# A change to a kernel

A Trainium2 kernel in raw Bass. Each change is traced through the code before it is run; then its result is given, and at the end why.

## The inputs

From the reference program:

~~~python
D_MODEL = 1024
BATCH = 1
SEQ = 256
DEPTH = 1
CHUNK = 64
D_PLE = 256
D_FF = 2816
D_CONV = 512
CONV_WIDTH = 31
N_HEADS_GLA = 4
D_GLA_K = 256
D_GLA_V = 512
HEAD_K = D_GLA_K // N_HEADS_GLA
HEAD_V = D_GLA_V // N_HEADS_GLA
GATE_RANK = 16
GATE_TAU = 16.0
D_MIX = D_CONV + D_GLA_V
D_IN = 2 * D_CONV + 2 * D_GLA_K + 2 * D_GLA_V + GATE_RANK
EPS = 1e-6
SPLIT_POINTS = (
    D_CONV,
    2 * D_CONV,
    2 * D_CONV + D_GLA_K,
    2 * D_CONV + 2 * D_GLA_K,
    2 * D_CONV + 2 * D_GLA_K + D_GLA_V,
    2 * D_CONV + 2 * D_GLA_K + 2 * D_GLA_V,
)
DEPTH_2 = 2
N_MIXERS = 2
N_A_LAYERS = (DEPTH_2 + 1) // 2
N_B_LAYERS = DEPTH_2 // 2
DA_HEADS = 8
DA_HEAD_DIM = 64
DA_V_DIM = 2 * DA_HEAD_DIM
Q_BLOCK = 128
REL_BUCKETS = 32
REL_MAX_EXACT = REL_BUCKETS // 2
REL_MAX_DIST = 128
SGU_CHUNK = 128
SGU_WIDTH = D_MODEL
SGU_GROUPS = 8
SGU_GROUP_DIM = SGU_WIDTH // SGU_GROUPS
N_MOD = 9
NEG_INF = -1e30
_drawn_inputs = setup_inputs
def setup_inputs(seed=0):
    out = dict(first_inputs(seed))
    for name, value in second_inputs(seed + 1).items():
        if name != "x":
            out[name + "_2"] = value
    return out
def setup_inputs(seed=0):
    import zlib
    import numpy as np
    out = dict(_drawn_inputs(seed))
    spreads = {}
    factors = {'conv_b': 3.447,
     'conv_ln_g': 2.671,
     'conv_ln_b': 7.12,
     'gate_b': 4.303,
     'gla_norm': 3.338,
     'ffn2_norm': 3.454,
     'ple_norm': 7.244,
     'ln_ffn1_2': 2.74,
     'ln_ffn2_2': 2.715,
     'attn_q_norm_2': 4.396,
     'attn_k_norm_2': 4.265,
     'attn_lq1_2': 64.0,
     'attn_lk1_2': 4.642,
     'attn_lq2_2': 48.104,
     'attn_subln_2': 12.989,
     'sgu_ln_g_2': 3.65,
     'sgu_ln_b_2': 25.606,
     'sgu_b_s_2': 2.712,
     'attn_lk2_2': 8.0}
    for name, (base, spread) in spreads.items():
        noise = np.random.default_rng([zlib.crc32(name.encode()), seed]).standard_normal(out[name].shape)
        drawn = base * np.exp(spread * noise) if base else spread * noise
        out[name] = __import__('jax').numpy.asarray(drawn.astype(out[name].dtype))
    for name, factor in factors.items():
        out[name] = (out[name] * factor).astype(out[name].dtype)
    return out
~~~

## The kernel

This version passes the check below. Parts that the changes do not touch are left out, as marked.

~~~python
from contextlib import ExitStack
import numpy as np
import concourse.bass as bass
from concourse import mybir
ALU = mybir.AluOpType
ACT = mybir.ActivationFunctionType
F32 = mybir.dt.float32
F32R = mybir.dt.float32r
I32 = mybir.dt.int32
AX_X = mybir.AxisListType.X
P = 128
T = 256
D = 1024
KT = D // P
# ... lines 15 to 17 left out
SLOTS = 3
CH = KT * NC
EPS = 1e-6
CONV = 31
CT = 4
HG = 4
CHUNK = 64
HA = 8
# ... lines 26 to 31 stand in the diff
TINY = 1e-36
ADA_W = 512
ADA_FFN = 9 * D // ADA_W // 2
ADA_PER = KT - 1
GATED = 2 * STEPS
# ... lines 37 to 39 left out
STAGES = [("ffn", FFN_CHUNKS), ("mix", 14), ("ffn", FFN_CHUNKS), ("ple", 5), ("renorm", 0),
          ("ffn", FFN_CHUNKS), ("attn", 16), ("ffn", FFN_CHUNKS), ("renorm", 0),
          ("ffn", FFN_CHUNKS), ("sgu", 12), ("ffn", FFN_CHUNKS), ("renorm", 0)]
BASE = [sum(c for _, c in STAGES[:n]) for n in range(len(STAGES))]
# ... lines 44 to 60 left out
def width(c):
    for n, (kind, count) in enumerate(STAGES):
        if kind == "ffn" and BASE[n] <= c < BASE[n] + count:
            return rows_of(c - BASE[n]) * NC
    return CH
ADA_STEPS = {a: 3 if a % 2 else 2 if a in (8, 14, 20) else 1 for a in range(3, GATED)}
ADA_STEPS.update({23: 4, 24: 3, 26: 4, 27: 3, 29: 4, 30: 3})
_slots = [a for a in sorted(ADA_STEPS) for _ in range(ADA_STEPS[a])]
# ... lines 69 to 74 stand in the diff
                  ("ln_out_2", 16), ("ln_ffn1_2", 16), ("ln_mix_2", 16), ("ln_ffn2_2", 16),
                  ("conv_b", 4), ("conv_ln_g", 4), ("conv_ln_b", 4), ("gla_norm", 4), ("conv_w", 4 * CONV),
# ... lines 77 to 82 left out
SKEW = 384
def two_blocks(nc, a, out):
    with ExitStack() as ctx:
        def sb(name, shape, dt=F32):
            return ctx.enter_context(nc.sbuf_tensor(name, shape, dt))
        def sem(name):
            return ctx.enter_context(nc.semaphore(name))
        raw = sb("raw", [P, SLOTS, CH])
# ... lines 91 to 96 stand in the diff
        ada = sb("ada", [P, 2, 4 * ADA_W])
        ada_acc = [sb(f"ada_acc{i}", [P, ADA_W]) for i in range(2)]
# ... lines 99 to 105 left out
        ones_c = sb("ones_c", [P, P])
        ones_v = sb("ones_v", [P, P])
        ones_1 = sb("ones_1", [P, P])
        eps_col = sb("eps_col", [P, 1])
# ... lines 110 to 131 left out
        cs_hi = sb("cs_hi", [P, KT, T], F32R)
        cs_lo = sb("cs_lo", [P, KT, T], F32R)
# ... lines 134 to 147 stand in the diff
        w_glr = carve(KT * 16).rearrange("p (k n) -> p k n", k=KT)
        top[0] = 0
        conv_y = carve(CT * T).rearrange("p (c t) -> p c t", c=CT)
        q_s, k_s, log_a, e_pos, e_neg, k_exp = (carve(2 * T) for _ in range(6))
        ke_t = carve(2 * T).rearrange("p (a n) -> p a n", a=2)
# ... lines 153 to 159 stand in the diff
        ada_flat = ada[:, :, :].rearrange("p a n -> p (a n)")
        q_dec, k_neg, q_neg, k_pos, k_end = (ada_flat[:, i * 2 * T:(i + 1) * 2 * T] for i in range(5))
        silu_r = ada_flat[:, 10 * T:14 * T].rearrange("p (c t) -> p c t", c=4)
        top[0] = KEPT
        bias_t = carve(HA * SKEW).rearrange("p (h j) -> p h j", h=HA)
        top[0] = 0
        q_raw, k_raw, qk_sq, q_n, k_n = (carve(2 * T) for _ in range(5))
        va = carve(2 * T).rearrange("p (a n) -> p a n", a=2)
        logit = [carve(2 * SKEW).rearrange("p (c j) -> p c j", c=2) for _ in range(2)]
        attn = carve(SKEW)
# ... lines 170 to 185 left out
        v_sum, v_mean, v_var, v_rt, v_rstd = (carve(2) for _ in range(5))
        banks8 = ctx.enter_context(nc.psum_tensor("banks8", [P, 8, 2 * T], F32))
        bank = [banks8[:, i, :] for i in (0, 1, 2, 3, 4, 6, 5, 7)]
        GATE_UP_AT, DOWN_AT = (4, 6, 2), (6, 0, 4, 2)
# ... lines 190 to 193 left out
        skew = nc.dram_tensor("skew_scratch", [HA, P, SKEW], F32).ap()
        raw_in = [sem(f"raw_in{i}") for i in range(SLOTS)]
# ... lines 196 to 201 stand in the diff
        xhi_ready, xs_ready, sq_added = sem("xhi_ready"), sem("xs_ready"), sem("sq_added")
        u_read, u_scaled = sem("u_read"), sem("u_scaled")
        silu_done, gu_ready, guhi_ready, gulo_ready = (sem(s) for s in ("silu_done", "gu_ready", "guhi_ready", "gulo_ready"))
        tile_done, side_added = sem("tile_done"), sem("side_added")
        ada_in = [sem("ada_in0"), sem("ada_in1")]
        gate_copied, gate_summed, up_copied, up_summed = \
            (sem(s) for s in ("gate_copied", "gate_summed", "up_copied", "up_summed"))
        ada_first, ada_step, ada_summed, ada_stored = (sem(s) for s in ("ada_first", "ada_step", "ada_summed", "ada_stored"))
        sq_folded, plain_added = sem("sq_folded"), sem("plain_added")
        cs_t, cs_hi_ready, cs_ready = sem("cs_t"), sem("cs_hi_ready"), sem("cs_ready")
        cols_in, consts_in = sem("cols_in"), sem("consts_in")
        memsets, dve_chain = sem("memsets"), sem("dve_chain")
        out_done = sem("out_done")
        S = {}
        def ev(name):
            if name not in S:
                S[name] = sem(name)
            return S[name]
        block = ctx.enter_context(nc.Block())
        def col(name, i=0):
            at = COLS[name][0] + i
            return cols[:, at:at + 1]
        def modc(layer, m, k, n=1):
            return mod[:, layer, 8 * m + k:8 * m + k + n]
        def norm_cols(n):
            plain = {0: "ffn1_norm", 1: "mix_norm", 2: "ffn2_norm", 3: "ple_norm", 4: "final_norm"}
            if n in plain:
                return (lambda k: col(plain[n], k)), None
            if n in (8, 12):
                return (lambda k: col("ln_out_2", 8 * (n // 12) + k)), None
            layer, j = (0, n - 5) if n < 8 else (1, n - 9)
            if JOINT[n]:
# ... lines 234 to 239 stand in the diff
        def shifts(n):
            return norm_cols(n)[1](0, KT).unsqueeze(2).to_broadcast([P, KT, 2])
# ... lines 242 to 263 left out
        def _(sp):
            def load(c, src):
                s = c % SLOTS
                if c == 0:
                    for g in range(4):
                        sp.dma_start(quarter(g, raw).rearrange("p (k n) -> p k n", k=2), src[:, 2 * g:2 * g + 2, :])\
# ... lines 270 to 276 stand in the diff
                return w[:, at:at + NC].rearrange("(k p) n -> p k n", p=P)
            def over_f(w, at):
                return w[at:at + NC, :].rearrange("(j p) n -> p j n", p=P)
            def load_ada(f, b, half):
                done = b + ADA_FFN * f
                if done:
                    sp.wait_ge(ada_step, ADA_PER * (done - 1) + (ADA_PER if half else 3))
                at = (b + f % 2 * ADA_FFN) * ADA_W
                src = a["ada_w_2"][f // 2, half * 512:(half + 1) * 512, at:at + ADA_W]
                sp.dma_start(ada[:, half, :].rearrange("p (k n) -> p k n", k=4),
                             src.rearrange("(k p) n -> p k n", p=P)).then_inc(ada_in[half], 16)
# ... lines 288 to 294 left out
            def ffn(n):
                gate, up, down = ffn_weights(n)
                f, c0 = FFN_NO[n], BASE[n]
                for i in range(FFN_CHUNKS):
                    if i < GATED:
                        load(c0 + i, over_k((gate, up)[i % 2], i // 2 * NC))
                    else:
                        pair, part = divmod(i - GATED, 3)
# ... lines 303 to 307 left out
                    if i == 4:
                        if f:
                            sp.wait_ge(x_ready, 8 * (n - JOINT[n]))
# ... lines 311 to 317 left out
            for i in range(X_PARTS):
                k = slice(i * KT // X_PARTS, (i + 1) * KT // X_PARTS)
                sp.dma_start(x[:, k, :], a["x"][:, k, :]).then_inc(x_in[i], 16)
            sp.dma_start(cols[:, :], a["cols"]).then_inc(cols_in, 16)
# ... lines 322 to 349 left out
            for k in range(0, KT, KT // X_PARTS):
                sp.wait_ge(x_ready, 8 * (len(STAGES) - 1) + k + KT // X_PARTS)
                sp.dma_start(out[:, k:k + KT // X_PARTS, :], x[:, k:k + KT // X_PARTS, :]).then_inc(out_done, 16)
            sp.wait_ge(out_done, 16 * X_PARTS)
        @block.gpsimd
        def _(pool):
            pool.memset(eps_col[:, :], EPS).then_inc(memsets, 1)
            pool.memset(one_col[:, :], 1.0).then_inc(memsets, 1)
            pool.memset(ones_d[:, :], 1.0 / D).then_inc(memsets, 1)
            pool.memset(ones_c[:, :], 1.0 / (CT * P)).then_inc(memsets, 1)
# ... lines 360 to 368 left out
            pool.dma_start(consts[:, :, :], a["consts"]).then_inc(consts_in, 16)
            pool.wait_ge(ev("rows_copied"), 1)
# ... lines 371 to 378 stand in the diff
                .then_inc(ev("gate_w_in"), 16)
            pool.dma_start(wup[0:16, :], a["gate_w_up"][0]).then_inc(ev("gate_w_in"), 16)
            pool.dma_start(wup[16:17, :], a["gate_b"]).then_inc(ev("gate_w_in"), 16)
# ... lines 382 to 387 stand in the diff
            pool.wait_ge(x_ready, 8 * 2)
            skewed = skew.rearrange("h p j -> (h p j)")
            for lo, n, at in ((SKEW - T, T, 0), (0, P, P)):
                src = bass.AP(skewed.tensor, P - 1 + at, [[SKEW - 1, P], [P * SKEW, HA], [1, n]])
                pool.dma_start(bias_t[:, :, (P if n == T else 0):(P if n == T else 0) + n], src)\
                    .then_inc(ev("bias_in"), 16)
            pool.wait_ge(x_ready, 8 * 8)
            pool.dma_start(ln_rows[:, 0, :], a["sgu_ln_g_2"][0:1, :].to_broadcast([P, D])).then_inc(ev("sgu_in"), 16)
            pool.dma_start(ln_rows[:, 1, :], a["sgu_ln_b_2"][0:1, :].to_broadcast([P, D])).then_inc(ev("sgu_in"), 16)
# ... lines 397 to 400 left out
        def _(act):
            def split(c):
                if c >= TOTAL:
                    return
                s = c % SLOTS
                act.wait_ge(raw_in[s], 16 * (c // SLOTS + 1))
                if c >= SLOTS:
                    act.wait_ge(chunks_done, c - SLOTS + 1)
                act.activation(w_hi[:, s, 0:width(c)], raw[:, s, 0:width(c)], ACT.Copy).then_inc(hi_ready, 1)
            def first_high(g):
                act.wait_ge(first_in[g], 16)
                act.activation(quarter(g, w_hi), quarter(g, raw), ACT.Copy).then_inc(first_hi if g < 3 else hi_ready, 1)
            def square(n, k):
# ... lines 414 to 417 left out
                if n + 1 < len(STAGES) and JOINT[n + 1]:
                    at = 8 * (n // 8) + k
                    act.activation(xn[:, k, :], x[:, k, :], ACT.Square, scale=joint_g[:, at:at + 1]).then_inc(sq_ready, 1)
                else:
                    act.activation(xn[:, k, :], x[:, k, :], ACT.Square).then_inc(sq_ready, 1)
            def plain_square(k):
                act.activation(ub[:, k, :], x[:, k, :], ACT.Square).then_inc(ev("plain_sq"), 1)
            def u_high(n, d, k):
                scale, shift = norm_cols(d)
# ... lines 427 to 431 left out
            def early(n, pair):
# ... lines 433 to 498 left out
            def ffn(n):
# ... lines 500 to 519 left out
                def ada_product(b):
# ... lines 521 to 525 left out
                    act.activation(ada_acc[done % 2][:, :], ada[:, 0, 0:ADA_W], ACT.Identity, scale=c_act[:, 0:1],
                                   bias=zero_col[:, :]).then_inc(ada_first, 1)
# ... lines 528 to 540 left out
                if d:
                    act.wait_ge(u_scaled, 2 * DEF_NO[n] + 1)
                    for j in range(2):
                        half = silu_g[:, j * T:(j + 1) * T]
                        bias = zero_col[:, :] if norm_cols(n)[1] is None else u_bias[:, 0, j, :]
# ... lines 546 to 576 left out
                for a in range(GATED + 1, FFN_CHUNKS):
                    split(c0 + a + 2)
                    if a == GATED + 1 and f == 1:
                        act.wait_ge(ev("p_in"), 16)
                        act.activation(p_hi[:, :, :], ub[:, 0:2, :], ACT.Copy).then_inc(ev("p_hi"), 1)
# ... lines 582 to 584 left out
            def mix(n):
# ... lines 586 to 588 left out
                for pair, s in ((0, c + 4), (1, c + 6)):
                    act.wait_ge(chunks_done, c + 2 * pair + 1)
                    if pair:
                        act.wait_ge(ev("glu_done"), 1)
                    act.activation(silu_g[:, :], bank[1 + 2 * pair][:, :], ACT.Sigmoid).then_inc(ev("conv_sig"), 1)
# ... lines 594 to 597 left out
                act.wait_ge(ev("rows_out"), 16)
                act.activation(q_s, bank[4][:, :], ACT.Copy, scale=HEAD_SCALE).then_inc(ev("qk_copied"), 1)
                split(c + 7)
                act.wait_ge(chunks_done, c + 6)
                act.activation(k_s, bank[5][:, :], ACT.Copy).then_inc(ev("qk_copied"), 1)
                act.wait_ge(ev("glr_done"), 1)
                act.wait_ge(ev("glr_ones"), 1)
                act.activation(glr[0:16, :], bank[MISC][0:16, 0:T], ACT.Copy).then_inc(ev("glr_copied"), 1)
# ... lines 606 to 610 left out
                act.preload_act_table_set(LN_EXP)
                act.activation(e_pos, bank[STAT][:, :], ACT.Abs).then_inc(ev("la_act"), 1)
                act.wait_ge(ev("la_act"), 1)
                act.activation(e_neg, e_pos, ACT.Exp, scale=-1.0).then_inc(ev("la_act"), 1)
                act.wait_ge(ev("la_act"), 2)
                act.activation(e_pos, e_neg, ACT.Ln, bias=one_col[:, :]).then_inc(ev("la_act"), 1)
                split(c + 9)
                act.wait_ge(chunks_done, c + 8)
                act.activation(v_tok[:, 1, :, :], bank[1][:, :].rearrange("p (a n) -> p a n", a=2), ACT.Copy)\
                    .then_inc(ev("v_copied"), 1)
# ... lines 621 to 645 stand in the diff
                    act.wait_ge(ev("o_log"), par + 1)
                    act.activation(r, r, ACT.Exp, scale=-0.5).then_inc(ev("o_rstd"), 1)
# ... lines 648 to 665 stand in the diff
                c = BASE[n]
# ... lines 667 to 680 left out
            def attention(n):
# ... lines 682 to 690 left out
                def turned(i, j):
                    act.wait_ge(ev("turned"), 2 * i + j + 1)
                    act.activation(attn_t, bank[MISC][:, 0:SKEW], ACT.Copy).then_inc(ev("turned_copied"), 1)
                def outs(i):
                    act.wait_ge(ev("pair_done"), i + 1)
                    act.activation(xn[:, 2 * i:2 * i + 2, :], bank[7][:, :].rearrange("p (a n) -> p a n", a=2),
                                   ACT.Copy).then_inc(ev("o_copied"), 1)
                def qk_in(i, which):
# ... lines 699 to 703 left out
                    act.activation((q_raw, k_raw)[which], bank[which][:, :], ACT.Copy).then_inc(ev("qk_raw"), 1)
                    act.activation(qk_sq, bank[which][:, :], ACT.Square).then_inc(ev("qk_sq"), 1)
                def qk_root(i, which):
# ... lines 707 to 709 left out
                    act.activation(rstd[:, :], bank[3][:, :], ACT.Ln, bias=eps_col[:, :]).then_inc(ev("qk_log"), 1)
# ... lines 711 to 817 left out
        def _(dve):
# ... lines 819 to 823 left out
            def split(c):
                if c >= TOTAL:
                    return
                s = c % SLOTS
                dve.wait_ge(hi_ready, c + 1)
                dve.tensor_tensor(w_lo[:, s, 0:width(c)], raw[:, s, 0:width(c)], w_hi[:, s, 0:width(c)].bitcast(F32),
                                  ALU.subtract).then_inc(lo_ready, 1)
# ... lines 831 to 834 left out
            def low(out_lo, t, hi, shift=None):
                if shift is None:
                    return dve.tensor_tensor(out_lo, t, hi.bitcast(F32), ALU.subtract)
                return dve.scalar_tensor_tensor(out=out_lo, in0=t, scalar=shift, in1=hi.bitcast(F32),
                                                op0=ALU.add, op1=ALU.subtract)
            def u_low(m, k):
                scale, shift = norm_cols(m)
# ... lines 842 to 854 left out
            def renormed(n, root):
                scale, _ = norm_cols(n)
# ... lines 857 to 859 left out
            def norm(n):
                scale, shift = norm_cols(n)
# ... lines 862 to 889 left out
            def ffn(n):
# ... lines 891 to 921 left out
                def two_sided(ks):
# ... lines 923 to 925 left out
                    for side in range(2):
                        for k in ks:
# ... lines 928 to 935 left out
                            src = banks8[:, DOWN_AT[k // 2] + k % 2, side * T:(side + 1) * T]
# ... lines 937 to 942 left out
                def early(pair):
# ... lines 944 to 962 left out
                if d:
# ... lines 964 to 968 left out
                    for j in range(2):
                        half = slice(j * T, (j + 1) * T)
                        bias = zero_col[:, :] if norm_cols(n)[1] is None else u_bias[:, 1, j, :]
# ... lines 972 to 983 left out
                for a in range(2, FFN_CHUNKS):
# ... lines 985 to 1003 left out
                    else:
                        pair, part = divmod(a - GATED, 3)
# ... lines 1006 to 1024 left out
                dve.tensor_copy(rows, bank[1][0:HA, 0:SKEW]).then_inc(ev("rows_copied"), 1)
# ... lines 1026 to 1044 left out
            def residual(n, done, banks=range(4), ks=range(KT), adds=True):
                kind = STAGES[n][0]
                layer, j = (0, n - 5) if n < 8 else (1, n - 9)
                for k in ks:
                    if k % 2 == 0:
                        dve.wait_ge(*done(k // 2))
                    src = bank[banks[k // 2]][:, (k % 2) * T:(k % 2 + 1) * T]
# ... lines 1052 to 1057 left out
                    dve.scalar_tensor_tensor(out=x[:, k, :], in0=src, scalar=factor, in1=x[:, k, :],
                                             op0=ALU.mult, op1=ALU.add).then_inc(x_ready, 1)
# ... lines 1060 to 1077 left out
            def modulation(layer, part):
# ... lines 1079 to 1081 left out
                for j, g in list(enumerate(("ln_ffn1_2", "ln_mix_2", "ln_ffn2_2")))[part:2 * part + 1]:
                    at = COLS[g][0] + 8 * layer
                    link(dve.scalar_tensor_tensor(out=a_col[:, layer, 8 * j:8 * j + 8],
                                                  in0=modc(layer, 3 * j + 1, 0, 8), scalar=one_col[:, :],
                                                  in1=cols[:, at:at + 8], op0=ALU.add, op1=ALU.mult))
# ... lines 1087 to 1092 left out
            conv_step = [0]
            def conv(count):
                for _ in range(count):
# ... lines 1096 to 1112 stand in the diff
                c = BASE[n]
# ... lines 1114 to 1156 stand in the diff
                    dve.wait_ge(ev("score_zero"), 2)
                    for i, (m, b) in enumerate(((low_mask, 4 + par), (up_mask, 2 + par))):
                        if i:
                            dve.wait_ge(ev("score_sel"), 2 * par + 1)
# ... lines 1161 to 1167 stand in the diff
                    .then_inc(ev("state"), 1)
                for i, src in ((1, bank[1][:, 0:T]), (2, bank[0][:, T:2 * T])):
                    for h in range(2):
                        dve.wait_ge(ev("state"), 2 * i - 1)
                        dve.scalar_tensor_tensor(out=state[:, i, h, :], in0=state[:, i - 1, h, :],
# ... lines 1173 to 1179 stand in the diff
                        h = 2 * hh + par
                        dve.scalar_tensor_tensor(out=xn[:, 4 + h, :], in0=bank[6 + par][:, hh * T:(hh + 1) * T],
                                                 scalar=col("gla_norm", h), in1=r[:, hh * T:(hh + 1) * T],
                                                 op0=ALU.mult, op1=ALU.mult).then_inc(ev("o_normed"), 1)
                dve.wait_ge(ev("silu_r"), 2)
                dve.wait_ge(ev("o_normed"), 4)
# ... lines 1186 to 1208 stand in the diff
                norm(n)
                split(c + 2)
# ... lines 1211 to 1222 left out
            def attention(n):
                c = BASE[n]
                def scored(i, j):
# ... lines 1226 to 1228 left out
                    for comp in range(2):
                        dve.wait_ge(ev("logits"), e + 1)
                        src = bank[(0 if e == 7 else 4) + comp]
                        dve.scalar_tensor_tensor(out=logit[j][:, comp, :], in0=src[:, 0:SKEW], scalar=HEAD_SCALE,
                                                 in1=bias_t[:, e, :], op0=ALU.mult, op1=ALU.add).then_inc(ev("logit"), 1)
# ... lines 1234 to 1319 left out
            def gating(n):
# ... lines 1321 to 1327 left out
                dve.scalar_tensor_tensor(out=b_pair, in0=b_hi.bitcast(F32), scalar=ident[0:2, 1:2], in1=b_mix,
                                         op0=ALU.mult, op1=ALU.subtract).then_inc(ev("b_pair"), 1)
# ... lines 1330 to 1343 left out
                for t in range(2):
                    dve.wait_ge(ev("v_scaled"), t + 1)
                    dve.tensor_tensor(v_g[:, t, :], v_g[:, t, :], ln_rows[:, 1, :], ALU.add).then_inc(ev("v_norm"), 1)
                split(c + 8)
                def lower(k):
                    dve.wait_ge(cs_hi_ready, 16 + k + 1)
                    low(cs_lo[:, k, :], xn[:, k, :], cs_hi[:, k, :]).then_inc(cs_ready, 1)
# ... lines 1351 to 1368 left out
        def _(pe):
            def mm3(out_, a_hi, a_lo, b_hi, b_lo, start, stop):
                pe.matmul(out_, a_hi, b_hi, start=start, stop=False, skip_group_check=True)
# ... lines 1372 to 1378 stand in the diff
                    for k, nb in [(k, nb) for nb in range(2) for k in range(KT)]:
                        ins = mm3(bank[b][:, nb * T:(nb + 1) * T], wh[:, k, nb * P:(nb + 1) * P],
                                  wl[:, k, nb * P:(nb + 1) * P], hi[:, k, :], lo[:, k, :],
                                  k == 0 and nb == 0, k == KT - 1)
                for k in range(KT) if each is not None else ():
                    halves = [(bank[b][:, nb * T:(nb + 1) * T], slice(nb * P, (nb + 1) * P)) for nb in range(2)]
# ... lines 1385 to 1410 left out
            def first_wide(s, at, hi, lo, n):
                wh, wl = lin(s, w_hi), lin(s, w_lo)
                for k in range(KT):
                    halves = [(banks8[:, at + nb, 0:T], slice(nb * P, (nb + 1) * P)) for nb in range(2)]
                    pe.wait_ge(xhi_ready, SPLIT_AT[n] + k + 1)
                    if n == 0 and k % 2 == 0:
                        pe.wait_ge(first_lo if k < 6 else lo_ready, k // 2 + 1 if k < 6 else 1)
# ... lines 1418 to 1495 left out
            def ffn(n):
# ... lines 1497 to 1550 left out
                for a in range(GATED, FFN_CHUNKS):
                    pair, part = divmod(a - GATED, 3)
# ... lines 1553 to 1569 left out
            def part_wide(s, b, ks, ready, first):
                wh, wl = lin(s, w_hi), lin(s, w_lo)
                for nb in range(2):
                    for k in ks:
                        if ready is not None and nb == 0:
                            pe.wait_ge(cs_ready, ready(k))
                        ins = mm3(bank[b][:, nb * T:(nb + 1) * T], wh[:, k, nb * P:(nb + 1) * P],
# ... lines 1577 to 1588 stand in the diff
                    arrived(c + j)
                    wide((c + j) % SLOTS, j, cs_hi, cs_lo)
            def outputs(c, cs, read=None):
                for j in range(4):
                    arrived(c + j)
                    if read is not None:
                        pe.wait_ge(read[0], read[1] + 2 * j + 2)
                    wide((c + j) % SLOTS, j, cs_hi, cs_lo, (cs_hi_ready, cs_ready, cs) if j == 0 else None)
            def mix(n):
# ... lines 1598 to 1650 left out
                for i in range(3):
                    r = slice(CHUNK * (i % 2), CHUNK * (i % 2) + CHUNK)
                    for h in range(HG):
                        o = bank[i % 2][64 * (h % 2):64 * (h % 2) + 64, (i // 2) * T + (h // 2) * P:(i // 2) * T + (h // 2 + 1) * P]
                        ins = pe.matmul(o, ke_t[r, i // 2, h * 64:(h + 1) * 64],
# ... lines 1656 to 1692 stand in the diff
                pe.wait_ge(ev("p_lo"), 1)
                arrived(c)
                over_two(c % SLOTS, lambda j: p_hi[:, j, :], lambda j: p_lo[:, j, :], True, True)
                for j in range(4):
# ... lines 1697 to 1699 left out
                    wide((c + 1 + j) % SLOTS, 4 + j % 2, xs_hi, xs_lo, (xhi_ready, xs_ready, SPLIT_AT[n]) if j == 0 else None)
# ... lines 1701 to 1904 left out
def kernel(**inputs):
# ... lines 1906 to 1911 left out
    parts = {k: a[k] for k in COLS}
    parts["conv_w"] = a["conv_w"][0].T.reshape(CT, P, CONV).transpose(0, 2, 1)
    for k in ("attn_q_norm_2", "attn_k_norm_2"):
        parts[k] = np.concatenate([a[k][0], a[k][0]])
# ... lines 1916 to 1938 left out
~~~

## The check

Each version is built for the chip and then run in the instruction-level simulator with its race detector on. The run must end, and the outputs must be finite and agree with the reference within bounds. A version can fail by a data race, a semaphore race, a deadlock, NaN or inf, wrong values, a read of memory that it has not written, or a refusal by the build. The simulator fills memory that was never written with NaN and refuses most reads of bytes that still belong to an earlier tile.

## Change 1, to the kernel above

~~~diff
--- before.py
+++ after.py
@@ -26,6 +26,7 @@
 HEAD_SCALE = CHUNK ** -0.5
 FILL = 2
 LN_EXP = "natural_log_exp_and_others"
+SILU = "silu_and_others"
 NB = 32
 LAMBDA_INIT = 0.2
 FLT_MAX = float(np.finfo(np.float32).max)
@@ -69,6 +70,7 @@
 assert len(_slots) == ADA_PER * ADA_FFN
 ADA_FROM, ADA_HALF, ADA_TO = ([_slots[ADA_PER * b + k] for b in range(ADA_FFN)] for k in (0, 2, ADA_PER - 1))
 ADA_BLOCKS = 2 * ADA_FFN
+POOLED = range(BASE[1] + 4, BASE[1] + 13)
 COLS = {}
 _at = 0
 for _name, _n in [("ffn1_norm", 8), ("mix_norm", 8), ("ffn2_norm", 8), ("ple_norm", 8), ("final_norm", 8),
@@ -91,6 +93,8 @@
         w_hi = sb("w_hi", [P, SLOTS, CH], F32R)
         w_lo = sb("w_lo", [P, SLOTS, CH], F32R)
         x = sb("x_res", [P, KT, T])
+        xs = sb("xs", [P, 2, KT, T + 2], F32R)
+        xs_hi, xs_lo = xs[:, 0, :, 0:T], xs[:, 1, :, 0:T]
         u_bias = sb("u_bias", [P, 2, 2, 1])
         xn = sb("xn", [P, KT, T])
         ub = sb("ub", [P, KT, T])
@@ -134,14 +138,12 @@
         KEPT = 2 * 2 * STEPS * T - 2 * KT * T
         ARENA = KEPT + HA * SKEW
         arena = sb("arena", [P, ARENA])
-        xs = sb("xs", [P, 2, KT, T + 2], F32R)
-        xs_hi, xs_lo = xs[:, 0, :, 0:T], xs[:, 1, :, 0:T]
         top = [KEPT]
         def carve(n, rows=P):
             top[0] += n
             assert top[0] <= ARENA, top[0]
             return arena[0:rows, top[0] - n:top[0]]
-        glu = carve(CT * (T + CONV - 1)).rearrange("p (c t) -> p c t", c=CT)
+        glu = carve(CT * T).rearrange("p (c t) -> p c t", c=CT)
         score = [carve(2 * T).rearrange("p (n t) -> p n t", n=4) for _ in range(2)]
         glr = carve(T, 32)
         wup = carve(T, 32)
@@ -153,7 +155,7 @@
         state = carve(3 * 2 * P).rearrange("p (c h v) -> p c h v", c=3, h=2)
         v_tok = carve(4 * T).rearrange("p (m a n) -> p m a n", m=2, a=2)
         o_rstd = [q_s, e_pos]
-        ln_mean_s, ln_rstd_s = carve(T), carve(T)
+        ln_rstd_s = carve(T)
         cum_end = carve(8)
         decay = carve(8)
         assert top[0] <= KEPT
@@ -196,6 +198,7 @@
         first_in = [sem(f"first_in{g}") for g in range(3)] + [raw_in[0]]
         first_hi, first_lo = sem("first_hi"), sem("first_lo")
         hi_ready, lo_ready, chunks_done = (sem(s) for s in ("hi_ready", "lo_ready", "chunks_done"))
+        pool_lo_ready = sem("pool_lo_ready")
         x_in = [sem(f"x_in{i}") for i in range(X_PARTS)]
         x_ready, sq_ready, ss_ready = sem("x_ready"), sem("sq_ready"), sem("ss_ready")
         log_ready, rstd_ready, t_ready = sem("log_ready"), sem("rstd_ready"), sem("t_ready")
@@ -234,6 +237,10 @@
                 return (lambda k: joint_a[:, 8 * layer + k:8 * layer + k + 1]), \
                     (lambda k, size=1: modc(layer, 3 * j, k, size))
             return (lambda k: a_col[:, layer, 8 * j + k:8 * j + k + 1]), (lambda k, size=1: modc(layer, 3 * j, k, size))
+        def low_part(c):
+            if c in POOLED:
+                return pool_lo_ready, c - POOLED[0] + 1
+            return lo_ready, c + 1 - (len(POOLED) if c > POOLED[-1] else 0)
         def deferred(n):
             m = n + 1 if n < len(STAGES) and STAGES[n][0] == "renorm" else n
             return m if m in DEFER else None
@@ -270,7 +277,7 @@
                             .then_inc(first_in[g], 16)
                     return
                 if c >= SLOTS:
-                    sp.wait_ge(lo_ready, c - SLOTS + 1)
+                    sp.wait_ge(*low_part(c - SLOTS))
                 sp.dma_start(raw[:, s, 0:width(c)].rearrange("p (k n) -> p k n", k=src.shape[1]), src)\
                     .then_inc(raw_in[s], 16)
             def over_k(w, at):
@@ -371,8 +378,6 @@
             pool.dma_start(bias_rows, rows).then_inc(ev("rows_out"), 16)
             pool.wait_ge(ev("rows_out"), 16)
             pool.dma_start(skew, bias_rows.unsqueeze(1).to_broadcast([HA, P, SKEW])).then_inc(ev("skew_out"), 16)
-            pool.memset(glu[:, :, 0:CONV - 1], 0.0).then_inc(ev("glu_pad"), 1)
-            pool.wait_ge(ev("glu_pad"), 1)
             pool.memset(glr, 1.0).then_inc(ev("glr_ones"), 1)
             pool.wait_ge(ev("glr_ones"), 1)
             pool.dma_start(w_glr, a["w_in"][0][:, 2560:2576].rearrange("(k p) n -> p k n", p=P))\
@@ -382,6 +387,11 @@
             for par in range(2):
                 pool.memset(score[par], 0.0).then_inc(ev("score_zero"), 1)
                 pool.wait_ge(ev("score_zero"), par + 1)
+            for c in POOLED:
+                s = c % SLOTS
+                pool.wait_ge(hi_ready, c + 1)
+                pool.tensor_tensor(w_lo[:, s, :], raw[:, s, :], w_hi[:, s, :].bitcast(F32), ALU.subtract)\
+                    .then_inc(pool_lo_ready, 1)
             pool.wait_ge(x_ready, 8 * 2)
             pool.dma_start(ub[:, 0:2, :], a["p"]).then_inc(ev("p_in"), 16)
             pool.wait_ge(ev("skew_out"), 16)
@@ -621,25 +631,41 @@
                 act.wait_ge(ev("cum_done"), 1)
                 act.activation(e_pos, bank[MISC][:, :], ACT.Exp).then_inc(ev("e_done"), 1)
                 act.activation(e_neg, bank[MISC][:, :], ACT.Exp, scale=-1.0).then_inc(ev("e_done"), 1)
-                split(c + 10)
                 act.wait_ge(ev("cum_end"), 1)
                 for i in range(8):
                     act.activation(k_exp[:, i * CHUNK:(i + 1) * CHUNK], bank[MISC][:, i * CHUNK:(i + 1) * CHUNK],
                                    ACT.Exp, scale=-1.0, bias=cum_end[:, i:i + 1]).then_inc(ev("k_exp"), 1)
                 act.activation(decay, cum_end, ACT.Exp).then_inc(ev("decay"), 1)
+                split(c + 10)
                 for m in range(2):
                     act.wait_ge(chunks_done, c + 9 + m)
                     act.activation(silu_r[:, 2 * m:2 * m + 2, :], bank[2 + m][:, :].rearrange("p (a n) -> p a n", a=2),
                                    ACT.Silu).then_inc(ev("silu_r"), 1)
-                    split(c + 11 + m)
-                act.preload_act_table_set(LN_EXP)
+                    if m == 0:
+                        split(c + 11)
                 act.wait_ge(ev("ke_turned"), 1)
                 act.activation(ke_t, bank[STAT][:, :].rearrange("p (a n) -> p a n", a=2), ACT.Copy)\
                     .then_inc(ev("ke_copied"), 1)
+                split(c + 12)
+                act.preload_act_table_set(LN_EXP)
+                act.wait_ge(ev("ln_centred"), 1)
+                act.activation(conv_y, ub[:, 0:4, :], ACT.Square).then_inc(ev("ln_sq"), 1)
                 for par in range(2):
                     act.wait_ge(ev("o_done"), par + 1)
                     act.activation(ub[:, 4 + 2 * par:6 + 2 * par, :], bank[6 + par][:, :].rearrange("p (a n) -> p a n", a=2),
                                    ACT.Square).then_inc(ev("o_sq"), 1)
+                act.wait_ge(ev("ln_var"), 1)
+                act.activation(ln_rstd_s, bank[3][:, 0:T], ACT.Ln, bias=eps_col[:, :]).then_inc(ev("ln_log"), 1)
+                act.wait_ge(ev("ln_log"), 1)
+                act.activation(ln_rstd_s, ln_rstd_s, ACT.Exp, scale=-0.5).then_inc(ev("ln_rstd"), 1)
+                act.preload_act_table_set(SILU)
+                for k in range(CT):
+                    act.wait_ge(ev("ln_t"), k + 1)
+                    act.activation(xn[:, k, :], conv_y[:, k, :], ACT.Silu, scale=col("conv_ln_g", k),
+                                   bias=col("conv_ln_b", k)).then_inc(ev("ln_silu"), 1)
+                    act.wait_ge(ev("ln_silu"), k + 1)
+                    act.activation(cs_hi[:, k, :], xn[:, k, :], ACT.Copy).then_inc(cs_hi_ready, 1)
+                act.preload_act_table_set(LN_EXP)
                 for par, r in enumerate(o_rstd):
                     act.wait_ge(ev("o_ms"), par + 1)
                     act.activation(r, bank[4 + par][:, :], ACT.Ln, bias=eps_col[:, :]).then_inc(ev("o_log"), 1)
@@ -648,18 +674,6 @@
                 for h in range(HG):
                     act.wait_ge(cs_t, h + 1)
                     act.activation(cs_hi[:, 4 + h, :], xn[:, 4 + h, :], ACT.Copy).then_inc(cs_hi_ready, 1)
-                act.wait_ge(ev("ln_centred"), 1)
-                act.activation(conv_y, ub[:, 0:4, :], ACT.Square).then_inc(ev("ln_sq"), 1)
-                act.wait_ge(ev("ln_var"), 1)
-                act.activation(ln_rstd_s, bank[3][:, T:2 * T], ACT.Ln, bias=eps_col[:, :]).then_inc(ev("ln_log"), 1)
-                act.wait_ge(ev("ln_log"), 1)
-                act.activation(ln_rstd_s, ln_rstd_s, ACT.Exp, scale=-0.5).then_inc(ev("ln_rstd"), 1)
-                for k in range(CT):
-                    act.wait_ge(ev("ln_t"), k + 1)
-                    act.activation(xn[:, k, :], conv_y[:, k, :], ACT.Silu, scale=col("conv_ln_g", k),
-                                   bias=col("conv_ln_b", k)).then_inc(ev("ln_silu"), 1)
-                    act.wait_ge(ev("ln_silu"), k + 1)
-                    act.activation(cs_hi[:, k, :], xn[:, k, :], ACT.Copy).then_inc(cs_hi_ready, 1)
                 for j in range(1, 4):
                     split(c + 12 + j)
             def ple(n):
@@ -1096,17 +1110,16 @@
                     i = conv_step[0]
                     if i >= CT * CONV:
                         return
-                    pair, j, k = i // (2 * CONV), (i % (2 * CONV)) // 2, i % 2
+                    pair, back, k = i // (2 * CONV), (i % (2 * CONV)) // 2, i % 2
                     k += 2 * pair
-                    src = glu[:, k, j:j + T]
-                    w = col("conv_w", k * CONV + j)
-                    if j == 0:
+                    src, y = glu[:, k, 0:T - back], conv_y[:, k, back:T]
+                    w = col("conv_w", k * CONV + CONV - 1 - back)
+                    if back == 0:
                         dve.wait_ge(ev("glu_done"), pair + 1)
-                        ins = dve.tensor_scalar(conv_y[:, k, :], src, w, col("conv_b", k), ALU.mult, ALU.add)
+                        ins = dve.tensor_scalar(y, src, w, col("conv_b", k), ALU.mult, ALU.add)
                     else:
                         dve.wait_ge(ev("conv_step"), i - 1)
-                        ins = dve.scalar_tensor_tensor(out=conv_y[:, k, :], in0=src, scalar=w, in1=conv_y[:, k, :],
-                                                       op0=ALU.mult, op1=ALU.add)
+                        ins = dve.scalar_tensor_tensor(out=y, in0=src, scalar=w, in1=y, op0=ALU.mult, op1=ALU.add)
                     ins.then_inc(ev("conv_step"), 1)
                     conv_step[0] += 1
             def mix(n):
@@ -1114,43 +1127,40 @@
                 split(c + 2)
                 split(c + 3)
                 def gated(pair):
-                    dve.wait_ge(ev("glu_pad"), 1)
+                    dve.wait_ge(ev("rows_out"), 16)
                     dve.wait_ge(ev("conv_sig"), pair + 1)
                     dve.wait_ge(chunks_done, c + 2 * pair + 2)
-                    dve.tensor_tensor(glu[:, 2 * pair:2 * pair + 2, CONV - 1:],
+                    dve.tensor_tensor(glu[:, 2 * pair:2 * pair + 2, :],
                                       bank[2 * pair][:, :].rearrange("p (a n) -> p a n", a=2),
                                       silu_g[:, :].rearrange("p (a n) -> p a n", a=2), ALU.mult)\
                         .then_inc(ev("glu_done"), 1)
+                def folded(k):
+                    dve.wait_ge(ev("conv_step"), 2 * CONV * (k // 2 + 1))
+                    if k == 1:
+                        ins = dve.tensor_tensor(ub[:, 0, :], conv_y[:, 0, :], conv_y[:, 1, :], ALU.add)
+                    else:
+                        dve.wait_ge(ev("conv_folded"), k - 1)
+                        ins = dve.tensor_tensor(ub[:, 0, :], ub[:, 0, :], conv_y[:, k, :], ALU.add)
+                    ins.then_inc(ev("conv_folded"), 1)
                 gated(0)
-                conv(4)
-                split(c + 4)
-                conv(10)
-                split(c + 5)
-                conv(5)
+                conv(CONV)
                 gated(1)
-                conv(3)
-                split(c + 6)
-                conv(10)
-                split(c + 7)
-                conv(12)
-                split(c + 8)
-                conv(16)
+                conv(CONV)
+                folded(1)
+                conv(29)
                 dve.wait_ge(ev("la_act"), 3)
                 dve.scalar_tensor_tensor(out=log_a, in0=bank[STAT][:, :], scalar=zero_col[:, :], in1=e_pos,
                                          op0=ALU.min, op1=ALU.subtract).then_inc(ev("log_a"), 1)
-                conv(2)
-                split(c + 9)
-                conv(8)
+                conv(10)
                 dve.wait_ge(ev("e_done"), 2)
                 dve.tensor_copy(cum_end, bank[MISC][:, :].rearrange("p (i t) -> p i t", t=CHUNK)[:, :, CHUNK - 1])\
                     .then_inc(ev("cum_end"), 1)
                 dve.wait_ge(ev("qk_copied"), 2)
                 for o, i0, i1 in ((q_dec, q_s, e_pos), (k_neg, k_s, e_neg), (q_neg, q_s, e_neg), (k_pos, k_s, e_pos)):
                     dve.tensor_tensor(o, i0, i1, ALU.mult).then_inc(ev("qk_scaled"), 1)
-                split(c + 10)
                 dve.wait_ge(ev("k_exp"), 8)
                 dve.tensor_tensor(k_end, k_s, k_exp, ALU.mult).then_inc(ev("k_end"), 1)
-                conv(14)
+                conv(CT * CONV)
                 dve.wait_ge(consts_in, 16)
                 for par in range(2):
                     dve.wait_ge(ev("scored"), par + 1)
@@ -1161,7 +1171,8 @@
                         dve.copy_predicated(score[par], m.bitcast(I32).unsqueeze(1).to_broadcast([P, 4, P]),
                                             bank[b][:, :].rearrange("p (n t) -> p n t", n=4)).then_inc(ev("score_sel"), 1)
                     if par == 0:
-                        conv(4)
+                        folded(2)
+                        folded(3)
                 dve.wait_ge(ev("kv_done"), 1)
                 dve.wait_ge(ev("decay"), 1)
                 dve.tensor_copy(state[:, 0, :, :], bank[0][:, 0:T].rearrange("p (h v) -> p h v", h=2))\
@@ -1173,7 +1184,21 @@
                                                  scalar=decay[:, 4 * h + i:4 * h + i + 1],
                                                  in1=src[:, h * P:(h + 1) * P], op0=ALU.mult, op1=ALU.add)\
                             .then_inc(ev("state"), 1)
-                conv(CT * CONV)
+                dve.wait_ge(ev("ln_mean"), 1)
+                dve.tensor_tensor(ub[:, 0:4, :], conv_y, bank[2][:, 0:T].unsqueeze(1).to_broadcast([P, 4, T]),
+                                  ALU.subtract).then_inc(ev("ln_centred"), 1)
+                dve.wait_ge(ev("ln_sq"), 1)
+                dve.tensor_tensor(conv_y[:, 0:2, :], conv_y[:, 0:2, :], conv_y[:, 2:4, :], ALU.add)\
+                    .then_inc(ev("ln_sq_folded"), 1)
+                dve.wait_ge(ev("ln_sq_folded"), 1)
+                dve.tensor_tensor(conv_y[:, 0, :], conv_y[:, 0, :], conv_y[:, 1, :], ALU.add)\
+                    .then_inc(ev("ln_sq_folded"), 1)
+                dve.wait_ge(ev("ln_rstd"), 1)
+                for k in range(CT):
+                    dve.tensor_tensor(conv_y[:, k, :], ub[:, k, :], ln_rstd_s, ALU.mult).then_inc(ev("ln_t"), 1)
+                for k in range(CT):
+                    dve.wait_ge(cs_hi_ready, k + 1)
+                    low(cs_lo[:, k, :], xn[:, k, :], cs_hi[:, k, :]).then_inc(cs_ready, 1)
                 for par, r in enumerate(o_rstd):
                     dve.wait_ge(ev("o_rstd"), par + 1)
                     for hh in range(2):
@@ -1186,23 +1211,8 @@
                 for h in range(HG):
                     dve.tensor_tensor(xn[:, 4 + h, :], xn[:, 4 + h, :], silu_r[:, h, :], ALU.mult).then_inc(cs_t, 1)
                 for h in range(HG):
-                    dve.wait_ge(cs_hi_ready, h + 1)
+                    dve.wait_ge(cs_hi_ready, 4 + h + 1)
                     low(cs_lo[:, 4 + h, :], xn[:, 4 + h, :], cs_hi[:, 4 + h, :]).then_inc(cs_ready, 1)
-                split(c + 11)
-                dve.wait_ge(ev("ln_mean"), 1)
-                dve.tensor_copy(ln_mean_s, bank[3][:, 0:T]).then_inc(ev("ln_mean_copied"), 1)
-                dve.wait_ge(ev("ln_mean_copied"), 1)
-                dve.tensor_tensor(ub[:, 0:4, :], conv_y, ln_mean_s.unsqueeze(1).to_broadcast([P, 4, T]), ALU.subtract)\
-                    .then_inc(ev("ln_centred"), 1)
-                split(c + 12)
-                dve.wait_ge(ev("ln_rstd"), 1)
-                dve.wait_ge(ev("ln_sq"), 1)
-                dve.wait_ge(ev("ln_var"), 1)
-                for k in range(CT):
-                    dve.tensor_tensor(conv_y[:, k, :], ub[:, k, :], ln_rstd_s, ALU.mult).then_inc(ev("ln_t"), 1)
-                for k in range(CT):
-                    dve.wait_ge(cs_hi_ready, 4 + k + 1)
-                    low(cs_lo[:, k, :], xn[:, k, :], cs_hi[:, k, :]).then_inc(cs_ready, 1)
                 projected(n, c + 10)
             def ple(n):
                 c = BASE[n]
@@ -1372,7 +1382,7 @@
                 pe.matmul(out_, a_hi, b_lo, start=False, stop=False, skip_group_check=True)
                 return pe.matmul(out_, a_lo, b_hi, start=False, stop=stop, skip_group_check=True)
             def arrived(c):
-                pe.wait_ge(lo_ready, c + 1)
+                pe.wait_ge(*low_part(c))
             def wide(s, b, hi, lo, each=None):
                 wh, wl = lin(s, w_hi), lin(s, w_lo)
                 if each is None:
@@ -1577,12 +1587,10 @@
                                   wl[:, k, nb * P:(nb + 1) * P], cs_hi[:, k, :], cs_lo[:, k, :],
                                   first and nb == 0 and k == ks[0], not first and k == ks[-1])
                 return ins
-            def outputs_in_parts(c, parts, early, late, ready, between):
+            def outputs_in_parts(c, parts, early, late, ready):
                 for j in range(parts):
                     arrived(c + j)
                     part_wide((c + j) % SLOTS, j, early, ready if j == 0 else None, True)
-                    if j == 1 and between is not None:
-                        between()
                 for j in range(parts):
                     part_wide((c + j) % SLOTS, j, late, ready if j == 0 else None, False).then_inc(chunks_done, 1)
                 for j in range(parts, 4):
@@ -1656,37 +1664,34 @@
                                         v_tok[r, h // 2, i // 2, (h % 2) * P:(h % 2 + 1) * P],
                                         start=(i < 2 and h < 2), stop=True, skip_group_check=True)
                 ins.then_inc(ev("kv_done"), 1)
+                pe.wait_ge(ev("conv_folded"), 3)
+                pe.wait_ge(ev("score_sel"), 2)
+                pe.matmul(bank[2][:, 0:T], ones_c[:, :], ub[:, 0, :], start=True, stop=True, skip_group_check=True)\
+                    .then_inc(ev("ln_mean"), 1)
                 for par in range(2):
-                    r = slice(64 * par, 64 * par + 64)
                     pe.wait_ge(ev("score_sel"), 2 * par + 2)
                     for hh in range(2):
                         for t in range(2):
                             pe.matmul(bank[6 + par][:, hh * T + t * P:hh * T + (t + 1) * P],
                                       v_tok[:, hh, t, par * P:(par + 1) * P], score[par][:, 2 * hh + t, :],
                                       start=(hh == 0 and t == 0), stop=False, skip_group_check=True)
-                    pe.wait_ge(ev("state"), 5)
+                pe.wait_ge(ev("state"), 5)
+                for par in range(2):
+                    r = slice(64 * par, 64 * par + 64)
                     for hh in range(2):
                         for i in range(1, 4):
                             at = hh * T + i * CHUNK
                             ins = pe.matmul(bank[6 + par][:, at:at + CHUNK], state[r, i - 1, hh, :],
                                             q_dec[r, at:at + CHUNK], start=False, stop=True, skip_group_check=True)
                     ins.then_inc(ev("o_done"), 1)
+                pe.wait_ge(ev("ln_sq_folded"), 2)
+                pe.matmul(bank[3][:, 0:T], ones_c[:, :], conv_y[:, 0, :], start=True, stop=True, skip_group_check=True)\
+                    .then_inc(ev("ln_var"), 1)
                 for par in range(2):
                     pe.wait_ge(ev("o_sq"), par + 1)
                     pe.matmul(bank[4 + par][:, :], ones_v[:, :], ub[:, 4 + 2 * par:6 + 2 * par, :], start=True, stop=True,
                               skip_group_check=True).then_inc(ev("o_ms"), 1)
-                pe.wait_ge(ev("conv_step"), CT * CONV)
-                for k in range(CT):
-                    ins = pe.matmul(bank[3][:, 0:T], ones_c[:, :], conv_y[:, k, :], start=(k == 0), stop=(k == CT - 1),
-                                    skip_group_check=True)
-                ins.then_inc(ev("ln_mean"), 1)
-                def variance():
-                    pe.wait_ge(ev("ln_sq"), 1)
-                    for k in range(CT):
-                        ins = pe.matmul(bank[3][:, T:2 * T], ones_c[:, :], conv_y[:, k, :], start=(k == 0),
-                                        stop=(k == CT - 1), skip_group_check=True)
-                    ins.then_inc(ev("ln_var"), 1)
-                outputs_in_parts(c + 10, 3, range(4, KT), range(4), lambda k: k - 3 if k >= 4 else k + 5, variance)
+                outputs_in_parts(c + 10, 3, range(4), range(4, KT), lambda k: k + 1)
             def ple(n):
                 c = BASE[n]
                 norm(n, True)
~~~

### Trace

1. Hunks in order.
   - A `SILU` set name and `POOLED = range(BASE[1]+4, BASE[1]+13)`.
   - `xs` allocated earlier with the same shape.
   - `glu` loses its 30 pad columns, and `ln_mean_s` goes.
   - Semaphore `pool_lo_ready` and helper `low_part`, used in `load` and `arrived`.
   - Pool drops the pad memset and gains nine subtracts into `w_lo`.
   - ACT: splits move, and the LayerNorm goes ahead of the GLA norm.
   - DVE: conv counts by `back`, `folded` sums go into `ub[:, 0]`, nine splits leave, and the LayerNorm moves.
   - PE: `ln_mean` in bank[2], `ln_var` in bank[3], par loop divided, output halves swapped, `between` dropped.

2. Chunk counts. With c = `BASE[1]`, POOLED is c+4 to c+12, nine chunks. The removed DVE splits are c+4, 5, 6, 7, 8, 9, 10, 11, 12, also nine. `split(c + 2)` and `split(c + 3)` stay. For c+3, `low_part` gives lo_ready c+4; for c+4, pool_lo_ready 1; for c+12, pool_lo_ready 9; for c+13, lo_ready c+14-9 = c+5, and c+4 increments precede that one. The counts match and each semaphore has one incrementing engine.

3. Slot reuse under Pool. Can Pool overwrite a `w_lo` slot still in use? For chunk c+4 it waits `hi_ready` c+5. ACT's split(c+4) first waited chunks_done c+2, so PE finished chunk c+1 of that slot and DVE's low write preceded it. `raw` is refilled for c+7 only after pool_lo_ready 1. DVE's later write for c+13 waits hi_ready c+14, behind chunks_done c+11. Width is CH for all mix chunks, so the full-slot AP is right. All operands are in SBUF, which Pool can reach; the Trainium skill bars it from PSUM only. Each element stays on its own partition, so the warning about stale bytes between Q7 cores does not arise.

4. Does Pool reach its loop in time? It waits `rows_copied`, `rows_out`, `glr_ones` and `score_zero`, all earlier producers. After the loop it waits x_ready 16, the end of mix, and `p` goes into `ub` only then. No cycle appears.

5. Convolution. Old: y[t] += w[j]·g[t+j-30]. New: back = 30-j, src `glu[:, k, 0:T-back]`, out `conv_y[:, k, back:T]`, column `CONV-1-back`. Trip i=0: back 0, k 0, full width with bias, weight 30. Trip i=61: back 30, k 1, src 0:226, out 30:256, weight 0. Trip i=62: back 0, k 2, waits glu_done 2. Trip 123: back 30, k 3. The wait `i - 1` covers step i-2 of the same channel. The zeros are no longer needed and every element is initialised by back 0.

6. Conv calls: 31+31 = 62, then `folded(1)` waits 62. Then 29 gives 91, 10 gives 101, and the rest gives 124. `gated(1)` comes before step 62. `folded(2)` waits 124 and conv_folded 1; `folded(3)` waits 2. PE waits 3. The three additions sum the four channels, and `ones_c` holds 1/512, so the mean is right.

7. Lost pad wait. `glu_pad` carried `rows_out`; the new `gated` waits `rows_out` 16 directly. The location of `rows` is left out, but Pool's writes to `glr`, `w_glr`, `wup` and `score` in the arena still follow its own `rows_out` wait, and ACT has its own. The carves above KEPT are 1024+1024+256+256+128 = 2688 of 3072. Below KEPT they shrink.

8. Early use of `ub[:, 0]`. Could the mix norm still read it? `gated(1)` waits chunks_done c+4, so PE has consumed complete `xs`, which follows the norm's chain. The lines of `norm` are left out.

9. Bank[2] for the mean. Par 0 scores are read from banks 4 and 2; the second read raises score_sel to 2. PE waits score_sel 2 before overwriting bank[2]. DVE then reads banks 5 and 3, which are different. The later writer of bank[2], output part j=2, comes after ln_sq_folded 2, hence after `ln_centred`. The centring op takes one PSUM input, which the Trainium skill allows. Closed.

10. Bank[3] for the variance. PE waited score_sel 4 in the par loop, so DVE finished with bank[3]. ACT reads it after ln_var. Output j=3 follows cs_ready waits, which follow `ln_rstd`. Banks 0 and 1 are held by state 5 before the outputs.

11. Divided par loop. Bank[6] and bank[7] each open with one start at hh=0, t=0; other columns find clear bits and overwrite; the state matmuls use start=False and add. Both groups are open at once but in different banks, so the rule on `first_mm` is kept. State reaches 1+2+2 = 5.

12. `conv_y` and `ub` chain. DVE centres into ub 0:4 after ln_mean, so PE has read ub[0]. ACT squares into conv_y after ln_centred. DVE folds 0:2 with 2:4, waits ln_sq_folded 1, folds 0 with 1, giving 2. PE multiplies conv_y[0]. DVE overwrites conv_y only after ln_rstd, which follows ln_var. The in-engine read-after-write has its semaphore wait, as the Trainium skill demands.

13. Order test for deadlock. ACT: ke_copied, split(c+12) on chunks_done c+10 (already met by silu_r m=1), ln_centred, o_done, ln_var. DVE: kv_done, decay, states, ln_mean, ln_sq, ln_rstd, cs_hi_ready 1..4, o_rstd. PE: kv_done, ln_mean, par loop, state 5, o_done, ln_sq_folded, ln_var, o_sq, o_ms, outputs. PE's ln_var needs only ACT's Square, issued before ACT waits o_done; o_done needs state 5, issued before DVE waits ln_mean. No circle.

14. Output counters. cs_hi_ready now counts LayerNorm as 1..4 and GLA as 5..8; DVE waits k+1 and 4+h+1. cs_ready follows, and PE uses `k + 1` for k 0..3 and then 4..7. The totals of 8 are unchanged for later stages.

15. Activation sets. Silu runs after `preload_act_table_set(SILU)`, and Ln and Exp after LN_EXP again. The Trainium skill does not name `silu_and_others`; its pattern matches the listed names.

16. Signature of `outputs_in_parts`. The printed caller passes five arguments. Whether a left-out stage calls it with six is not printed; nothing shown does so.

17. Weighing. No printed fault was found. The riskiest new access is Pool's write of `w_lo` beside DVE and PE; `pool.wait_ge(hi_ready, c + 1)` behind ACT's chunks_done wait closes it. Residual doubt is on the set name, the unseen callers and the float32r output on Pool. The forecast is a pass.

Verdict before the run: it passes the check (chance of passing: 82 in 100).

### Result

The version passed the check. It also gave the right result on a Trainium2 chip.

## Why change 1 passed

A near version failed with a data race:

~~~text
RaceCondition: Single-core race (core 0)
WRITE(arena) without proper synchronization with prior op READ(arena) that updates rows_out to 16, but this WRITE only waited on rows_out >= 0. The prior op is SDMA packets on SWDGE queue 0 (qPoolDynamic) engines 0,1,2,3,4,5,6,7 (#4 on engine 0).
Prior Instruction I-730 :  PL DMACopy wait:S[rows_copied]>=1 out=[dt.float32@bias_rows_scratch_set:[[384, 8], [1, 384]]] in=[dt.float32@arena_set+7560:[[10240, 8], [1, 384]]] queue=qPoolDynamic mode=Copy oob_is_err=True cce_op=AluOpType.bypass single_packet=False ant_dge_precooked=False  update:S[rows_out]+=16
[cut]
~~~

From that version to this one:

~~~diff
--- before.py
+++ after.py
@@ -1128,4 +1128,5 @@
                 split(c + 3)
                 def gated(pair):
+                    dve.wait_ge(ev("rows_out"), 16)
                     dve.wait_ge(ev("conv_sig"), pair + 1)
                     dve.wait_ge(chunks_done, c + 2 * pair + 2)
@@ -1185,5 +1186,5 @@
                             .then_inc(ev("state"), 1)
                 dve.wait_ge(ev("ln_mean"), 1)
-                dve.tensor_tensor(ub[:, 0:4, :], conv_y, bank[1][:, T:2 * T].unsqueeze(1).to_broadcast([P, 4, T]),
+                dve.tensor_tensor(ub[:, 0:4, :], conv_y, bank[2][:, 0:T].unsqueeze(1).to_broadcast([P, 4, T]),
                                   ALU.subtract).then_inc(ev("ln_centred"), 1)
                 dve.wait_ge(ev("ln_sq"), 1)
@@ -1665,5 +1666,6 @@
                 ins.then_inc(ev("kv_done"), 1)
                 pe.wait_ge(ev("conv_folded"), 3)
-                pe.matmul(bank[1][:, T:2 * T], ones_c[:, :], ub[:, 0, :], start=True, stop=True, skip_group_check=True)\
+                pe.wait_ge(ev("score_sel"), 2)
+                pe.matmul(bank[2][:, 0:T], ones_c[:, :], ub[:, 0, :], start=True, stop=True, skip_group_check=True)\
                     .then_inc(ev("ln_mean"), 1)
                 for par in range(2):
~~~

The easiest break was the arena region that `glu` shares with the bias rows. Pool's DMA reads `rows` and raises `rows_out`, and `gated` writes `glu` over the same columns.

The message's pitch of 10240 is `ARENA`. Subtracting `HA * SKEW` = 3072 puts `KEPT` at 7168. The new `glu` spans 7168 to 8191, and the DMA reads 7560 to 7943 on 8 partitions. `gated(0)` writes 7168 to 7679, so it already overlaps.

The passing kernel before the change was protected by `glu_pad`: Pool raised it only after `pool.wait_ge(ev("rows_out"), 16)`, and DVE waited on it. The change removes the memset and that semaphore. The new `dve.wait_ge(ev("rows_out"), 16)` restores the order directly.

The near version lacks that line. The message reports an arena WRITE that waited only `rows_out >= 0` against I-730's read. The writer's id is cut, so likely it is the multiply in `gated`. The rule comes from the message: an engine's write must be ordered after the DMA that reads those bytes.

The near version also put the mean in `bank[1][:, T:2 * T]` while DVE may read `bank[1][:, 0:T]` for `state`. The Trainium skill's PSUM page makes such a bank overlap a collision. Not run as a separate failure. Here `bank[2]` and the `score_sel` 2 wait avoid it.

The trace in hindsight. Step 7 decided the arena question: it saw that `glu_pad` had carried `rows_out` and that `gated` now waits for it directly. It left the position of `rows` open, and the message's offset 7560 shows the overlap was real.

Step 13 is false in "PE's ln_var needs only ACT's Square". PE waits `ln_sq_folded` 2, which needs two DVE additions after `ln_sq`, and those stand behind DVE's centring. The order still closes. Step 15 is too broad in "Silu runs after `preload_act_table_set(SILU)`": that holds for the LayerNorm's Silu, while the Silu into `silu_r` runs after the Exp calls with no such preload before it.

Step 8 rested on the left-out `norm` lines, step 15 guessed at `silu_and_others`, and step 16 left unseen callers open. The pass settles the set name, the callers and Pool's float32r output for this build. The separate chip run gave the right result.

To carry over. When a memset and its semaphore are removed from a shared arena, list the earlier waits that semaphore carried, here `rows_out`, and check that each later writer of those bytes still waits for them.
